# A change to a kernel

A Trainium2 kernel in Tile. Each change is traced through the code before it is run; then its result is given, and at the end why.

## The inputs

From the reference program:

~~~python
D_MODEL = 1024
BATCH = 1
SEQ = 1024
DEPTH = 1
CTX_LEN = 256
GRID_W = 64
D_MIX = D_MODEL
W_A = D_MIX // 4
W_B = D_MIX // 4
W_C = D_MIX // 4
W_D = D_MIX - W_A - W_B - W_C
MLSTM_HEADS = 4
MLSTM_HD = W_A // MLSTM_HEADS
MLSTM_CHUNK = 64
SGU_GROUPS = 4
SGU_GD = W_B // SGU_GROUPS
SGU_CHUNK = 128
CONV_WIDTH = 31
CONV_PAD = CONV_WIDTH // 2
S5_P = 16
S5_GROUPS = W_D // S5_P
S5_N = 64
D_FF = -(-8 * D_MODEL // (3 * 256)) * 256
ALPHA = (2 * DEPTH) ** 0.25
BETA = (8 * DEPTH) ** -0.25
LN_EPS = 1e-5
OFF_B = 4 * W_A + 4 * MLSTM_HEADS
OFF_C = OFF_B + 2 * W_B
OFF_D = OFF_C + 2 * W_C
P_IN = OFF_D + W_D
kernel_name = 'hybrid_parallel_mlstm_sgu_conv_s5_dit'
_first_inputs = setup_inputs
_narrow_inputs = setup_inputs
~~~

The reference program's inputs, by name, type and shape:

~~~text
x: float32 [1, 1024, 1024]
c: float32 [1, 1024]
ctx: float32 [1, 256, 1024]
c_ctx: float32 [1024]
w_mod: float32 [1, 1024, 6144]
b_mod: float32 [1, 6144]
w_in: float32 [1, 1024, 2320]
mlstm_gate_bias: float32 [1, 16]
mlstm_norm_w: float32 [1, 256]
sgu_ln_w: float32 [1, 256]
sgu_ln_b: float32 [1, 256]
sgu_w: float32 [1, 4, 128, 128]
sgu_b: float32 [1, 4, 128]
conv_w: float32 [1, 31, 256]
conv_b: float32 [1, 256]
conv_ln_w: float32 [1, 256]
conv_ln_b: float32 [1, 256]
s5_a_re: float32 [1, 2, 16, 64]
s5_a_im: float32 [1, 2, 16, 64]
s5_log_dt: float32 [1, 2, 16]
s5_b_re: float32 [1, 16, 64, 16]
s5_b_im: float32 [1, 16, 64, 16]
s5_c_re: float32 [1, 16, 16, 64]
s5_c_im: float32 [1, 16, 16, 64]
s5_d: float32 [1, 256]
s5_glu_w: float32 [1, 256, 256]
s5_glu_b: float32 [1, 256]
w_out: float32 [1, 1024, 1024]
ln1_w: float32 [1, 1024]
ln1_b: float32 [1, 1024]
w_ffn_in: float32 [1, 1024, 5632]
w_ffn_out: float32 [1, 2816, 1024]
ln2_w: float32 [1, 1024]
ln2_b: float32 [1, 1024]
~~~

## The kernel

This version passes the check below. Parts that the changes do not touch are left out, as marked.

~~~python
import itertools
import math
from contextlib import ExitStack
import numpy as np
import concourse.bass as bass
import concourse.tile as tile
from concourse import mybir
F32 = mybir.dt.float32
F32R = mybir.dt.float32r
I32 = mybir.dt.int32
AF = mybir.ActivationFunctionType
ALU = mybir.AluOpType
MUL, ADD, SUB, MAX, MIN = ALU.mult, ALU.add, ALU.subtract, ALU.max, ALU.min
MAGIC = 12582912.0
def bc(ap, shape):
    return ap.to_broadcast(shape)
class Env:
    pass
class Slices:
    def __init__(self, t):
        self.t, self.o = t, 0
    def __call__(self, shape, rows=128):
        n = 1
        for s in shape:
            n *= s
        x = self.t[0:rows, self.o:self.o + n]
        self.o += n
        assert self.o <= self.t.shape[1]
        if len(shape) == 2:
            x = x.rearrange("p (a b) -> p a b", b=shape[1])
        elif len(shape) == 3:
            x = x.rearrange("p (a b c) -> p a b c", b=shape[1], c=shape[2])
        return x
# ... lines 34 to 50 left out
def s5_pre(e, pool, tab):
    nc = e.nc
    v, a, pe = nc.vector, nc.scalar, nc.tensor
    S = Env()
    par = pool.tile([128, 568], F32, name="s5par")
# ... lines 56 to 59 left out
    cut, cut2 = (Slices(pool.tile([128, 1280], F32, name="s5U", tag="s5U", bufs=2)) for _ in range(2))
# ... lines 61 to 63 left out
    def t16(n, keep=False):
        return pool.tile(C16, F32, name=n) if keep else cut([16])
# ... lines 66 to 77 left out
    v.tensor_scalar(ph, ph, inv, None, op0=MUL)
    hi, lo = t16("s5hi"), t16("s5lo")
    v.tensor_scalar(hi, ph, 3072.0, 3072.0, op0=ADD, op1=SUB)
    v.tensor_tensor(lo, ph, hi, op=SUB)
    S.hi8, S.lo8 = t16("s5hi8", True), t16("s5lo8", True)
    f8 = t16("s5f8")
# ... lines 84 to 88 left out
    PS = [128, 16, 9]
# ... lines 90 to 95 left out
    v.tensor_tensor(f, f, n, op=SUB)
    v.tensor_tensor(n, lidx, bc(lo[:, :, None], PS), op=MUL)
    v.tensor_tensor(f, f, n, op=ADD)
    a.activation(s1, f, AF.Sin, scale=math.pi)
    a.activation(s2, f, AF.Sin, scale=math.pi / 2)
    S.pr, S.pi = pool.tile(PS, F32, name="s5pr"), pool.tile(PS, F32, name="s5pi")
# ... lines 102 to 128 left out
    S.Bb = pool.tile([128, 2, 2, 8, 16], F32, name="s5Bb")
    BS = [128, 8, 16]
    tb = pool.tile([128, 8, 16], F32, name="s5tb", tag="s5TT")
# ... lines 132 to 140 left out
    S.dd = pool.tile([32, 8, 16], F32, name="s5dd")
    v.tensor_tensor(S.dd, bc(dsk[:, :, None], [32, 8, 16]), bc(e.dl16[0:32, None, :], [32, 8, 16]), op=MUL)
    return S
NP = 2
def s5_unit_tables(e, S, u, tp, wp):
# ... lines 146 to 148 left out
    WT = tp.tile([128, NP, 2, 2, 128], F32, name="s5W", tag="s5W")
    V = tp.tile([128, 2, 2, NP, 9, 16], F32, name="s5V", bufs=2)
    WS = [128, NP, 8, 16]
    VS = [128, NP, 9, 16]
    for d in range(2):
        dp = slice(d * 8 + P0, d * 8 + P0 + NP)
        pr, pi = S.pr[:, dp, :], S.pi[:, dp, :]
        if d == 0:
            prw, piw = pr[:, :, 7::-1], pi[:, :, 7::-1]
        else:
            prw, piw = pr[:, :, 0:8], pi[:, :, 0:8]
        prw, piw = bc(prw[:, :, :, None], WS), bc(piw[:, :, :, None], WS)
        Br, Bi = (bc(S.Bb[:, d, i, P0:P0 + NP, None, :], WS) for i in range(2))
        wr, wi, t1 = (wp.tile(WS, F32, name=f"s5{x}", tag=f"s5{x}") for x in ("S0", "S1", "tc"))
# ... lines 163 to 166 left out
        t2 = wp.tile(WS, F32, name="s5tc", tag="s5tc")
# ... lines 168 to 180 left out
        t1, t2 = (wp.tile(VS, F32, name=f"s5t{x}", tag=f"s5t{x}") for x in "ab")
# ... lines 182 to 184 left out
        t1, t2 = (wp.tile(VS, F32, name=f"s5t{x}", tag=f"s5t{x}") for x in "ab")
# ... lines 186 to 189 left out
    BD = e.mx.tile([128, 4, NP, 32], F32, name="cxn", tag="cxn")
# ... lines 191 to 194 left out
    TT = wp.tile([32, NP, 15, 16], F32, name="s5TT", tag="s5TT")
    for pp in range(NP // 2):
        ps = e.ps("b")
        for x in range(2):
            P = pp * 2 + x
# ... lines 200 to 211 left out
    dr = e.dram.tile([32, NP, 240], F32, name="s5dr")
    e.dma(dr, TT.rearrange("p P l q -> p P (l q)"))
    M = tp.tile([128, NP, 2, 128], F32, name="s5M", tag="s5M", bufs=2)
# ... lines 215 to 218 left out
    Ec = tp.tile([128, 2, NP, 160], F32, name="s5Ec")
    Es = tp.tile([128, 2, NP, 2, 160], F32, name="s5Es")
    for d in range(2):
        f, n = Es[:, d, :, 1], wp.tile([128, NP, 160], F32, name="s5ta", tag="s5ta")
# ... lines 223 to 238 left out
    T = Env()
    T.WT, T.V, T.M, T.Ec, T.Es = WT, V, M, Ec, Es
    return T
def s5_unit(e, S, T, u, U, Yg, wp):
# ... lines 243 to 246 left out
    for P in range(NP):
        SS = []
        for d in range(2):
            dp = d * 8 + P0 + P
            ps = e.ps("b")
            X = ps[:, 0:320].rearrange("p (r c) -> p r c", r=2)
# ... lines 253 to 256 left out
            t1, t2, s = (wp.tile([128, 2, 160], F32, name=f"s5{x}", tag=f"s5{x}") for x in ("r1", "r2", "sc"))
            Ec, Es = T.Ec[:, d, P, None, :], T.Es[:, d, P]
            if d:
                X = X[:, :, ::-1]
# ... lines 261 to 267 left out
            SD = wp.tile([128, 2, 128], F32, name=f"s5S{d}", tag=f"s5S{d}")
            q1, q2 = (wp.tile([128, 2, 128], F32, name=f"s5{x}", tag=f"s5{x}") for x in ("r2", "sc"))
            v.tensor_tensor(q1, t1[:, :, w], bc(Ec[:, :, w], [128, 2, 128]), op=MUL)
            v.tensor_tensor(q2, t1[:, :, w], Es[:, :, w], op=MUL)
            v.tensor_tensor(SD if d == 0 else SD[:, :, ::-1], q1, q2[:, ::-1], op=SUB)
            SS.append(SD)
        for d in range(2):
# ... lines 275 to 287 left out
def s5_out(e, Yg, y0, yT, gw, gb, wp):
# ... lines 289 to 296 left out
    for m in range(2):
        for half in range(2):
# ... lines 299 to 302 left out
            sg = wp.tile([128, 512], F32, name="s5sg", tag="s5M", bufs=2)
            a.activation(sg, ps, AF.Sigmoid, bias=gb[:, m:m + 1])
            v.tensor_tensor(yT[:, m, half * 512:(half + 1) * 512], y0[m][:, half * 512:(half + 1) * 512], sg, op=MUL)
NEG = -1.0e30
HO = (0, 2, 1, 3)
def mlstm_consts():
# ... lines 309 to 312 left out
    for b in (0, 64):
        for h in range(4):
            for i in range(10):
                r = b + h * 10 + i
                sel1[r, i] = 1
                sel2[r, i * 4 + HO.index(h)] = 1
                dl[r, HO.index(h)] = 1
                if i == 0:
                    rst[:, r] = NEG
# ... lines 322 to 325 left out
def mlstm_gates(e, Gk, page, kp):
    nc = e.nc
    v, a, pe = nc.vector, nc.scalar, nc.tensor
    G = Env()
    N = 104
# ... lines 331 to 342 left out
    IF = cut([2, 128])
# ... lines 344 to 347 left out
    I, F = IF[0:N, 0], IF[0:N, 1]
# ... lines 349 to 382 left out
    G.dec = kp.tile([128, 2, 2, 10], F32, name="mdec")
# ... lines 384 to 389 left out
    Q = cut([3, 128])
    nc.gpsimd.memset(Q, 0.0)
    hl = kp.tile([128, 4, 128], F32R, name="mhl", tag="mD", bufs=3)
    hi, lo, nh, nl = (hl[0:N, i] for i in range(4))
    v.tensor_copy(hi, av)
    v.tensor_tensor(lo, av, hi.bitcast(F32), op=SUB)
    v.tensor_scalar(nh, A, -1.0, None, op0=MUL)
    v.scalar_tensor_tensor(nl, A, -1.0, nh.bitcast(F32), op0=MUL, op1=SUB)
    G.AL, G.R = [], []
    for d in range(2):
        q = slice(d * 64, d * 64 + 40)
        R = (lambda x: x) if d == 0 else (lambda x: x[:, ::-1])
# ... lines 402 to 404 left out
        AL = kp.tile([128, 128], F32R, name=f"mAL{d}")
        RR = kp.tile([128, 4, 128], F32R, name=f"mR{d}")
        nc.gpsimd.memset(AL.bitcast(F32), 0.0)
        nc.gpsimd.memset(RR.bitcast(F32), 0.0)
        for x, (s1, s2) in enumerate(((hi, nh), (lo, nl))):
            o = slice(x * 64, x * 64 + 40)
            v.tensor_copy(R(AL[o]), s1[q].bitcast(F32))
            src = s2[q].bitcast(F32)
            src = src if d == 0 else src[:, ::-1]
            v.tensor_tensor(RR[o], bc(src[:, None, :], [40, 4, 128]), bc(e.dl4[q, :, None], [40, 4, 128]), op=MUL)
        G.AL.append(AL)
# ... lines 416 to 419 left out
    G.TW = kp.tile([128, 3, 2, 40], F32, name="mTW")
    for d in range(2):
        pv = ps[:, 0:3 * N].rearrange("p (i n) -> p i n", i=3)[:, :, d * 64:d * 64 + 40]
        if d == 0:
            a.activation(G.TW[:, :, d], pv, AF.Exp)
        else:
            pv, tv = (x.rearrange("p i (h c) -> p i h c", h=4) for x in (pv, G.TW[:, :, d]))
            for i in range(3):
# ... lines 428 to 430 left out
def mlstm_states(e, G, kxc, vxc, kT, vx, C, wp):
    nc = e.nc
    v, a, pe = nc.vector, nc.scalar, nc.tensor
    C0 = wp.tile([128, 2, 2, 65], F32, name="mC0", tag="mC0")
    def delta(ps, d, i, k, vv):
        if d:
            i = 1 - i if i < 2 else 11 - i
        ke = wp.tile([128, 4, 64], F32, name="mke", tag="mtmp", bufs=2)
        v.tensor_tensor(ke, k.rearrange("p (h k) -> p h k", h=4),
                        bc(G.TW[:, 0, d].rearrange("p (h c) -> p h c", h=4)[:, :, i:i + 1], [128, 4, 64]), op=MUL)
        for h in range(4):
            hh = h % 2
            pe.matmul(ps[hh * 64:hh * 64 + 64, h // 2, d, :], lhsT=ke[:, h, :], rhs=vv[:, h, :], start=True, stop=True)
    def bank():
        return e.ps("b")[:, 0:260].rearrange("p (r d x) -> p r d x", r=2, d=2)
    def step(o, prev, d, i, add):
        for r in range(2):
            v.scalar_tensor_tensor(o[:, r], prev[:, r], G.dec[:, r, d, i:i + 1], add[:, r], op0=MUL, op1=ADD)
    for i in range(2):
        ps = bank()
        for d in range(2):
            j = i if d == 0 else 1 - i
            delta(ps, d, i, kxc[:, j], vxc[:, j])
            if i == 0:
                v.tensor_copy(C0[:, :, d], ps[:, :, d])
            else:
                step(C[:, 7 * d, :, d], C0[:, :, d], d, i, ps[:, :, d])
    for c in range(8):
# ... lines 459 to 472 left out
def mlstm_chunk(e, G, c, qT, kT, vx, hb, wp):
# ... lines 474 to 476 left out
    S = [e.ps("a") for _ in range(2)]
    for r in range(2):
        for hh in range(2):
            q = slice(hh * 64, hh * 64 + 64)
            pe.matmul(S[hh][:, r * 128:(r + 1) * 128], lhsT=kT[q, r, tk], rhs=qT[q, r, tk], start=True, stop=True)
    step = lambda d: 2 + c if d == 0 else 9 - c
    D = []
    for d in range(2):
# ... lines 485 to 492 left out
        D.append(wp.tile([128, 4, 128], F32, name="mD", tag="mD", bufs=3))
        a.activation(D[d].rearrange("p h t -> p (h t)"), ps, AF.Exp)
    for d in range(2):
        for hh in range(2):
            P = D[d][:, hh * 2:hh * 2 + 2]
            v.tensor_tensor(P, S[hh][:, 0:256].rearrange("p (r t) -> p r t", r=2), P, op=MUL)
    tmp = wp.tile([128, 2, 4, 65], F32, name="mtmp", tag="mtmp", bufs=2)
    I = [e.ps("a") for _ in range(2)]
# ... lines 501 to 514 left out
    r = wp.tile([128, 2, 2, 2], F32, name="mr")
# ... lines 516 to 520 left out
    t2 = wp.tile([128, 8, 64], F32, name="mt2", tag="mD", bufs=3)
# ... lines 522 to 524 left out
def mlstm_norm(e, hb, sq, c0, nw, sig, yT, wp, NC=4):
    nc = e.nc
    v, a, pe = nc.vector, nc.scalar, nc.tensor
    K = NC * 4
    X = hb.rearrange("p c h d -> p (c h) d")
    mu = wp.tile([128, K], F32, name="mmu")
# ... lines 531 to 545 left out
def sgu_consts(e, lnb, bsb, wsT, B):
    v, a, pe = e.nc.vector, e.nc.scalar, e.nc.tensor
    ps = e.ps("c")
    for g in range(4):
        pe.matmul(ps[(g % 2) * 64:(g % 2) * 64 + 64, (g // 2) * 128:(g // 2 + 1) * 128],
                  lhsT=bc(e.one, [128, 64]), rhs=wsT[:, g, :], start=True, stop=True)
    for j in range(2):
        v.scalar_tensor_tensor(B[:, j], ps[:, j * 128:(j + 1) * 128], lnb[:, j:j + 1], bsb[:, j], op0=MUL, op1=ADD)
def ln_stats(e, srcs, wp, tag, n):
    v = e.nc.vector
    st = wp.tile([128, len(srcs), 6], F32, name=f"{tag}st")
    mv = wp.tile([128, len(srcs), 2], F32, name=f"{tag}mv")
    for i, s in enumerate(srcs):
        v.bn_stats(st[:, i], s)
        v.bn_aggr(mv[:, i], st[:, i])
    e.nc.scalar.activation(mv[:, :, 1], mv[:, :, 1], AF.Sqrt, bias=e.eps)
    v.reciprocal(mv[:, :, 1], mv[:, :, 1])
    v.scalar_tensor_tensor(mv[:, :, 0], mv[:, :, 0], -1.0, mv[:, :, 1], op0=MUL, op1=MUL)
    return mv
def sgu_norm(e, gv, c0, wp):
    mv = ln_stats(e, [gv[:, c0 + i] for i in range(4)], wp, "g", 256)
    for i in range(4):
        g = gv[:, c0 + i]
        e.nc.scalar.activation(g, g, AF.Identity, scale=mv[:, i, 1:2], bias=mv[:, i, 0:1])
def sgu_mix(e, vn, h, wsT, B, lnw, yT, wp):
    v, pe = e.nc.vector, e.nc.tensor
    for j in range(2):
# ... lines 573 to 578 left out
        t = wp.tile([128, 4, 128], F32, name="gwl", tag="gwl")
# ... lines 580 to 583 left out
def conv_sums(e, wc, ws):
    v = e.nc.vector
    v.tensor_tensor(ws[:, :, 0:15], wc[:, :, 0:30:2], wc[:, :, 1:31:2], op=ADD)
    v.tensor_copy(ws[:, :, 15], wc[:, :, 30])
def conv_taps(e, ap, j, wc, ws, bcol, p0, p1):
# ... lines 589 to 599 left out
    for k in range(16):
        o = xo[:, :, 0:32] if k == 15 else p1
        v.scalar_tensor_tensor(o, xo[:, :, k:k + 32], ws[:, j, k:k + 1], p1, op0=MUL, op1=ADD if k else SUB)
def conv_norm(e, x, y, q, lnw, lnb, wp):
    v, a, pe = e.nc.vector, e.nc.scalar, e.nc.tensor
# ... lines 605 to 611 left out
    xn = wp.tile([128, 2, 256], F32, name="cxn")
# ... lines 613 to 621 left out
D = 1024
DFF = 2816
NFF = DFF // 128
ALPHA = 2.0 ** 0.25
PASSES = ((0, 0), (0, 1), (1, 0))
CST = (("ident", 128), ("jrow", 160), ("dl16", 16), ("dl4", 4), ("rst", 104),
       ("sel1", 10), ("sel2", 40), ("maskf", 128), ("maskb", 128))
VEC = (("b1", "b_mod", 0, 16), ("b2", "b_mod", 16, 24), ("mnw", "mlstm_norm_w", 0, 2), ("glw", "sgu_ln_w", 0, 2),
       ("glb", "sgu_ln_b", 0, 2), ("cb", "conv_b", 0, 2), ("clw", "conv_ln_w", 0, 2), ("clb", "conv_ln_b", 0, 2),
       ("gb", "s5_glu_b", 0, 2), ("l1w", "ln1_w", 0, 8), ("l1b", "ln1_b", 0, 8))
TCOLS = tuple((n, c + b * 128) for n, c, nb in (("q", 0, 2), ("k", 256, 2), ("o", 768, 2), ("u", 1040, 2), ("ca", 1552, 2),
                                                ("cg", 1808, 2), ("d", 2064, 2)) for b in range(nb))
def layout(x):
# ... lines 635 to 638 left out
    g["cols"] = f(np.concatenate([kp(x["c"]), kp(x["c_ctx"])] + [kp(x[src][0])[:, k0:k0 + nk] for _, src, k0, nk in VEC]
                               + [np.tile(np.eye(32, 2, dtype=np.float32), (4, 1))], 1))
# ... lines 641 to 660 left out
    g["wo"] = f(x["w_out"][0].reshape(4, 2, 128, 2, 512).transpose(3, 0, 2, 1, 4))
    g["w2"] = f(x["w_ffn_out"][0].reshape(NFF // 2, 2, 128, 2, 512).transpose(1, 3, 2, 0, 4).reshape(4, 128, NFF // 2, 512))
    g["w2k"] = f(x["w_ffn_out"][0].reshape(NFF // 2, 2, 128, 2, 512).transpose(0, 2, 1, 3, 4).reshape(NFF // 2, 128, 4, 512))
    return g
def const_table():
    c = mlstm_consts()
    c["ident"] = np.eye(128, dtype=np.float32)
    c["jrow"] = np.tile(np.arange(160, dtype=np.float32), (128, 1))
    c["dl16"] = np.tile(np.eye(16, dtype=np.float32), (8, 1))
    return np.ascontiguousarray(np.concatenate([c[n] for n, _ in CST], 1))
ORDER = """ctx_v ctx_k conv_in.0 conv_in.1 conv_w val gates key states query chunk.0 chunk.3 chunk.2 sgu_v mod.0 chunk.1 sgu_w out_gate mod.1
norm.0 mod.2 chunk.4 norm.2 taps.1 sgu_u gate1 sgu.0 taps.0 conv_n.0 conv_n.1 chunk.5 chunk.6 chunk.7 sgu.1 norm.6 conv_n.2
conv_n.3 norm.4"""
def body(tc, A, out):
# ... lines 675 to 679 left out
    with st:
        cp = st.enter_context(tc.tile_pool(name="const", bufs=1))
        pg = st.enter_context(tc.tile_pool(name="pages", bufs=9))
        sg = st.enter_context(tc.tile_pool(name="stage", bufs=2))
        pp = st.enter_context(tc.tile_pool(name="psum", bufs=1, space=bass.MemoryType.PSUM))
        e.dram = st.enter_context(tc.tile_pool(name="dram", bufs=2, space=bass.MemoryType.DRAM))
        banks = {"mm": 3, "a": 2, "b": 2, "c": 1}
        e.ps = lambda tag: pp.tile([128, 512], F32, name=tag, tag=tag, bufs=banks[tag])
        ps_mm = lambda: e.ps("mm")
        page = lambda shape, dt=F32: pg.tile(shape, dt, name="pg", tag="pg")
        e.tmp = lambda shape, n: sg.tile(shape, F32, name=n, tag=n)
        ld = nc.sync.dma_start
        def e_dma(o, i, slow=False):
            if slow:
                return gp.dma_start(o, i, allow_slow_non_contiguous=True)
            return nc.sync.dma_start(o, i)
        e.dma = e_dma
        cols = cp.tile([128, 88], F32, name="cols")
        ld(cols, A["cols"])
        cst = cp.tile([128, sum(n for _, n in CST)], F32, name="cst")
# ... lines 700 to 704 left out
        oz = cp.tile([128, 3], F32, name="oz")
# ... lines 706 to 709 left out
        ccol = cp.tile([128, 16], F32, name="ccol")
# ... lines 711 to 717 left out
        mx = tc.alloc_tile_pool(name="mx", bufs=1, side="right")
        e.mx = mx
        s5 = tc.alloc_tile_pool(name="s5", bufs=1)
        modc = s5.tile([128, 16, 2], F32, name="modc")
        mc = modc.rearrange("p (a j) s -> p a j s", a=2)
        b1 = col["b1"].rearrange("p (a j) -> p a j", a=2)
        def wload(src, nk, width):
            raw = sg.tile([128, nk, width], F32, name="raw", tag="raw")
            ld(raw, src)
            return raw
        def quarter_slot(shape, dt):
            return sg.tile(shape, dt, name="whl", tag="whl", bufs=4)
        def split2(hi, lo, r):
            with tc.high_priority():
                a.copy(hi, r)
                v.tensor_tensor(lo, r, hi.bitcast(F32), op=SUB)
        def wsplit(raw, scale=None, pool_tag=None):
            nk, width = raw.shape[1:]
            if scale is not None:
                gp.tensor_tensor(raw, raw, scale, op=MUL)
            n = nk if pool_tag else nk // 2
            hls = []
            for k in range(0, nk, n):
                hl = (pool_tag or quarter_slot)([128, 2, n, width], F32R)
                split2(hl[:, 0], hl[:, 1], raw[:, k:k + n])
                hls.append(hl)
            return lambda wi, k: hls[k // n][:, wi, k % n]
        def wtile(src, nk, width, **kw_):
            return wsplit(wload(src, nk, width), **kw_)
# ... lines 747 to 749 left out
        def projT(W, halves, rhs, cps=None, mm=None, ks=range(8), acc=None, first=True, last=True):
            ps, cpt = acc or ({h: (mm or ps_mm)() for h in halves}, e.ps("a") if cps else None)
            for i, k in enumerate(ks):
                for n, (wi, hi) in enumerate(PASSES):
                    f = dict(start=(first and i == 0 and n == 0), stop=(last and i == len(ks) - 1 and n == 2))
                    for h in halves:
                        pe.matmul(ps[h], lhsT=W(wi, k), rhs=rhs(hi, h, k), **f)
                    if cps:
                        pe.matmul(cpt[:, 0:256], lhsT=W(wi, k), rhs=cps(hi, k), **f)
            return ps, cpt
        def projK(Ws, lhs, ps):
            for k in range(8):
                for n, (wi, hi) in enumerate(PASSES):
                    pe.matmul(ps, lhsT=lhs(hi, k), rhs=Ws[k // 4](wi, k % 4),
                              start=(k == 0 and n == 0), stop=(k == 7 and n == 2))
        hc = [page([128, 8, 256], F32R), mx.tile([128, 8, 256], F32R, name="yd", tag="yd")]
        H = [[None] * 4 for _ in range(2)]
        Hr = lambda hl, h, k: H[hl][k // 2][:, k % 2, h * 512:(h + 1) * 512]
        hcr = lambda hl, k: hc[hl][:, k]
        c32 = s5.tile([128, 8, 32], F32, name="c32", tag="s5M", bufs=2)
        v.memset(c32, 0.0)
        a.activation(c32[:, :, 0:2], cols[:, 0:16].rearrange("p (s k) -> p k s", s=2), AF.Silu)
        xs = mx.tile([128, 3, D], F32, name="xt", tag="ap")
        cx, ws, Wd = {}, {}, []
        def arrive(k):
            if k % 3 == 2:
                ws[k] = [s5.tile([128, 4, 256], F32, name="s5W", tag="s5W"), s5.tile([128, 4, 256], F32, name="s5V", bufs=2)]
            else:
                w = mx.tile([128, 8, 256], F32, name="vx", tag="vx") if k % 3 else s5.tile([128, 8, 256], F32, name="s5Yg", tag="s5Yg")
# ... lines 779 to 787 left out
            cx[k] = s5.tile([128, 256], F32, name=n, tag=n)
# ... lines 789 to 792 left out
        def mods(k):
            pm = e.ps("b")
            for n in range(2):
                for g in range(4):
                    pe.matmul(pm[g * 32:(g + 1) * 32, 0:256], lhsT=c32[:, n * 4 + g, :], rhs=ws[k][n][:, g],
                              start=(n == 0), stop=(n == 1))
            mrow[k] = e.tmp([128, 512], "hs")
            a.copy(mrow[k][:, 0:256], pm[:, 0:256])
        def modulate(k):
# ... lines 802 to 806 left out
            if k % 2 == 0:
                for hl in range(2):
                    H[hl][k // 2] = page([128, 2, D], F32R)
            for s_, x, hi, lo in ((0, xs[:, k % 3], H[0][k // 2][:, k % 2], H[1][k // 2][:, k % 2]),
                                  (1, cx[k], hc[0][:, k], hc[1][:, k])):
                a.activation(x, x, AF.Identity, scale=modc[:, 8 + k, s_:s_ + 1], bias=modc[:, k, s_:s_ + 1])
                a.copy(hi, x)
                v.tensor_tensor(lo, x, hi.bitcast(F32), op=SUB)
        acc = [(dict(enumerate(e.ps(t) for t in tags)), e.ps(c)) for tags, c in ((("mm", "mm"), "a"), (("mm", "a"), "c"))]
        zero = e.tmp([128, 512], "hs")
        gp.memset(zero, 0.0)
        pw = e.ps("b")
        def warm(n):
            for _ in range(n):
                pe.matmul(pw, lhsT=zero[:, 0:128], rhs=zero, start=True, stop=True)
        def products(b, k):
            projT(Wd[b], (0, 1), Hr, hcr, ks=(k,), acc=acc[b], first=(k == 0), last=(k == 7))
        with tc.manual_schedule():
            for k in range(3):
                arrive(k)
# ... lines 827 to 847 left out
        S = s5_pre(e, s5, A["s5p"])
# ... lines 849 to 852 left out
        kxc = mx.tile([128, 2, 256], F32, name="kxc", tag="kxc")
        vxc = mx.tile([128, 2, 4, 65], F32, name="vxc", tag="vxc")
        Gk = cp.tile([128, 10, 16], F32, name="Gk")
        gbias = cp.tile([128, 16], F32, name="gbias")
        gp.dma_start(gbias, A["mlstm_gate_bias"].to_broadcast([128, 16]))
        wvg = lambda: [wtile(A["wv"][kh], 4, 272) for kh in range(2)]
        def evac_vg(ps, vdst, j):
            a.copy(vdst[:, :, 0:64], ps[:, 0:256].rearrange("p (h x) -> p h x", h=4))
            gp_ones(vdst)
            v.tensor_tensor(Gk[:, j], ps[:, 256:272], gbias, op=ADD)
        def gp_ones(vdst):
            gp.memset(vdst[:, :, 64:65], 1.0)
        def mod_acc(acc, wt, c0):
            n = acc.shape[-1]
            for k in range(8):
                w = wt()
                ld(w, wm[k * 128:(k + 1) * 128, c0:c0 + n])
                if k:
                    v.scalar_tensor_tensor(acc, w, ccol[:, k:k + 1], acc, op0=MUL, op1=ADD)
                else:
                    v.tensor_scalar(acc, w, ccol[:, k:k + 1], None, op0=MUL)
        m2c = cp.tile([128, 24], F32, name="m2c")
        def mod_late(groups, acc_, wt, tag):
            for i in groups:
                acc = acc_()
                mod_acc(acc, wt, (4 + i) * 512)
                ps = e.ps(tag)
                for j in range(4):
                    pe.matmul(ps[:, j:j + 1], lhsT=acc[:, j * 128:(j + 1) * 128], rhs=e.one, start=True, stop=True)
                v.tensor_tensor(m2c[:, i * 4:i * 4 + 4], ps[:, 0:4], col["b2"][:, i * 4:i * 4 + 4], op=ADD)
        U = []
        zd = e.dram.tile([2, 128, 8, 192], F32, name="zd")
        for b in range(2):
            zs = s5.tile([128, 8, 160], F32, name="s5zs", tag=("s5Yg", "s5V")[b], bufs=b + 1)
# ... lines 887 to 892 left out
            Ub = s5.tile([128, 8, 192], F32, name="s5U", bufs=2)
# ... lines 894 to 897 left out
        Yg = s5.tile([128, 8, 256], F32, name="s5Yg", tag="s5Yg")
        NU = 8 // NP
        T = T0
        for u in range(NU):
            s5_unit(e, S, T, u, Ug, Yg, s5)
            if u < NU - 1:
                T = s5_unit_tables(e, S, u + 1, s5, s5)
        gw = s5.tile([128, 2, 256], F32, name="s5gw", tag="s5TT")
        gp.dma_start(gw, A["s5_glu_w"][0].rearrange("(k p) m -> p k m", p=128))
        y["d"] = mx.tile([128, 2, 1024], F32, name="yd", tag="yd")
        s5_out(e, Yg, [s5.tile([128, 1024], F32, name="s5U", bufs=2) for _ in range(2)], y["d"], gw, col["gb"], s5)
        s5.release()
        step = {}
        def do(f):
            step[f.__name__] = f
            return f
        X = Env()
        @do
        def ctx_k():
            Wk = [wtile(A["wk"][kh], 4, 256) for kh in range(2)]
            for j in range(2):
                ps = ps_mm()
                projK(Wk, ctxl(j), ps[:, 0:256])
                a.activation(kxc[:, j], ps[:, 0:256], AF.Copy, scale=0.125)
        @do
        def ctx_v():
            Wv = wvg()
            for j in range(2):
                ps = ps_mm()
                projK(Wv, ctxl(j), ps[:, 0:272])
                evac_vg(ps, vxc[:, j], j)
        ap = mx.tile([128, 2, 16, 96], F32, name="ap", tag="ap")
        gp.memset(ap, 0.0)
        y["c"] = ap.rearrange("p j r t -> p j (r t)")[:, :, 0:D]
        def conv_in(j):
            ps, _ = projT(wtile(wT["ca"][j], 8, 128), (0, 1), Hr)
            for h in range(2):
                a.copy(ap[:, j, h * 8:h * 8 + 8, 15:79], ps[h].rearrange("p (r t) -> p r t", t=64))
            ps, _ = projT(wtile(wT["cg"][j], 8, 128), (0, 1), Hr)
            for h in range(2):
                th = e.tmp([128, 512], "hs").rearrange("p (r t) -> p r t", t=64)
                w_ = ap[:, j, h * 8:h * 8 + 8, 15:79]
                with tc.high_priority():
                    a.activation(th, ps[h].rearrange("p (r t) -> p r t", t=64), AF.Tanh, scale=0.5)
                    v.scalar_tensor_tensor(w_, th, 1.0, w_, op0=ADD, op1=MUL)
        @do
        def conv_w():
            X.wc = mx.tile([128, 2, 31], F32, name="wc")
            gp.dma_start(X.wc, A["conv_t"])
            tc.keep_in_program_order(v.tensor_scalar(X.wc, X.wc, 0.5, None, op0=MUL))
            X.wcs = mx.tile([128, 2, 16], F32, name="wcs")
            conv_sums(e, X.wc, X.wcs)
        @do
        def val():
            X.vx = mx.tile([128, 8, 4, 65], F32, name="vx", tag="vx")
            Wv = wvg()
            for j in range(8):
                ps = ps_mm()
                projK(Wv, lat(j), ps[:, 0:272])
                evac_vg(ps, X.vx[:, j], 2 + j)
        def latT(o, name, func, **kw_):
            for b in range(2):
                ps, _ = projT(wtile(wT[name][b], 8, 128), (0, 1), Hr)
                for h in range(2):
                    a.activation(o[:, b, h * 512:(h + 1) * 512], ps[h], func, **kw_)
            return o
        pg2 = st.enter_context(tc.tile_pool(name="pages2", bufs=4, reuse_waits="tile"))
        page2 = lambda shape, dt=F32: pg2.tile(shape, dt, name="pg2", tag="pg2")
        mp = tc.alloc_tile_pool(name="mixers", bufs=1, side="right", reuse_waits="tile")
        @do
        def gates():
            cr = mp.tile([128, 434], F32R, name="cr")
            v.tensor_copy(cr[:, 0:128], e.ident)
            v.tensor_copy(cr[:, 128:434], cst[:, off["sel1"].start:off["maskb"].stop])
            e.identr, e.sel1, e.sel2 = cr[:, 0:128], cr[:, 128:138], cr[:, 138:178]
            e.mask = cr[:, 178:434].rearrange("p (d t) -> p d t", d=2)
            X.G = mlstm_gates(e, Gk, mp.tile([128, 2080], F32, name="mC", tag="mC"), mp)
        @do
        def key():
            X.kT = latT(page([128, 2, 1024]), "k", AF.Copy, scale=0.125)
        @do
        def states():
            C = mp.tile([128, 8, 2, 2, 65], F32, name="mC", tag="mC")
            mlstm_states(e, X.G, kxc, vxc, X.kT, X.vx, C, mp)
            X.hb = C.rearrange("p c r d x -> p c (r d) x")[:, :, :, 0:64]
        @do
        def query():
            X.qT = latT(page2([128, 2, 1024]), "q", AF.Copy)
        @do
        def out_gate():
            y["a"] = latT(page2([128, 2, 1024]), "o", AF.Sigmoid)
        def chunk(c):
            mlstm_chunk(e, X.G, c, X.qT, X.kT, X.vx[:, c], X.hb[:, c], mp)
        def norm(c):
            mlstm_norm(e, X.hb[:, c:c + 2], mp.tile([128, 8, 64], F32, name="msq", tag="mD", bufs=3), c, col["mnw"],
                       y["a"], y["a"], mp, NC=2)
        mq = iter(range(99))
        def mod(i):
            mod_late(range(i, i + 1), lambda: mx.tile([128, 512], F32, name="macc", tag="kxc"),
                     lambda: mx.tile([128, 512], F32, name="mw", tag=("vxc", "mw")[next(mq) % 2]), "c")
        @do
        def sgu_u():
            y["b"] = latT(page2([128, 2, 1024]), "u", AF.Gelu_apprx_tanh)
        @do
        def sgu_v():
            X.gv = page2([128, 8, 256])
            Wb = [wtile(A["wb"][kh], 4, 256) for kh in range(2)]
            for j2 in range(4):
                ps = ps_mm()
                for i in range(2):
                    projK(Wb, lat(j2 * 2 + i), ps[:, i * 256:(i + 1) * 256])
                a.activation(X.gv[:, j2 * 2:j2 * 2 + 2].rearrange("p i x -> p (i x)"), ps, AF.Gelu_apprx_tanh)
        @do
        def gate1():
            g1d = page([128, 2, D])
            X.g1 = g1d[:, 1]
            for i in range(8):
                v.tensor_scalar(g1d[:, 0, i * 128:(i + 1) * 128], e.ident, m2c[:, i:i + 1], None, op0=MUL)
            for c in range(2):
                cs_ = slice(c * 512, (c + 1) * 512)
                ps = ps_mm()
                pe.matmul(ps, lhsT=bc(e.one, [128, 128]), rhs=g1d[:, 0, cs_], start=True, stop=True)
                a.copy(X.g1[:, cs_], ps)
        @do
        def sgu_w():
            X.wsT, X.B = mp.tile([128, 4, 128], F32, name="gw"), mp.tile([128, 2, 128], F32, name="gbs", tag="mC0")
            gp.dma_start(X.wsT, A["sgu_wt"])
            gp.dma_start(X.B, A["sgu_bb"])
            sgu_consts(e, col["glb"], X.B, X.wsT, X.B)
        def sgu_half(hf):
            sgu_norm(e, X.gv, hf * 4, mp)
            sgu_mix(e, X.gv, hf, X.wsT, X.B, col["glw"], y["b"], mp)
        def taps(j):
            conv_taps(e, ap[:, j], j, X.wc, X.wcs, col["cb"], mx.tile([128, 16, 33], F32, name="cp0"),
                      mx.tile([128, 16, 32], F32, name="cxn", tag="cxn"))
        def conv_n(q):
            conv_norm(e, ap, y["c"], q, col["clw"], col["clb"], mx)
        def run(order):
            for n in order.split():
                if n in step:
                    step[n]()
                else:
                    f, i = n.rsplit(".", 1)
                    dict(conv_in=conv_in, chunk=chunk, norm=norm, mod=mod, sgu=sgu_half, taps=taps, conv_n=conv_n)[f](int(i))
        run(ORDER)
        sh2, sc2 = (m2c[:, i * 8:(i + 1) * 8] for i in (1, 2))
        s2, b2 = (cp.tile([128, 8], F32, name=n) for n in ("s2", "b2"))
        lns = cp.tile([128, 8, 14], F32, name="Gk", tag="Gk")
        def stats(t):
            st6, mv = lns[:, t, 0:12], lns[:, t, 12:14]
            v.bn_aggr(mv, st6)
            v.tensor_scalar(mv[:, 1:2], mv[:, 1:2], 1e-5, None, op0=ADD)
            a.activation(mv[:, 1:2], mv[:, 1:2], AF.Sqrt)
            v.reciprocal(mv[:, 1:2], mv[:, 1:2])
            return mv
        def layer_norm(r, t, dst):
            mv = stats(t)
            v.tensor_scalar(mv[:, 0:1], mv[:, 0:1], mv[:, 1:2], -1.0, op0=MUL, op1=MUL)
            a.activation(dst, r, AF.Identity, scale=mv[:, 1:2], bias=mv[:, 0:1])
        XN = []
        H2 = [[[None, None], [None, None]] for _ in range(2)]
        Yr = lambda hl, h, k: Y[hl][h][k // 4][:, k % 4]
        H2r = lambda hl, h, k: H2[hl][h][k // 4][:, k % 4]
        Y = [[[None, None], [None, None]] for _ in range(2)]
        KORD = (6, 7, 2, 3, 4, 5, 0, 1)
        def out_proj(half):
            for kk in (1, 0):
                for hl in range(2):
                    Y[hl][half][kk] = page([128, 4, 512], F32R)
                for n, i0 in ((("d", 2), ("c", 0)) if kk else (("b", 2), ("a", 0))):
                    src = y[n][:, :, half * 512:(half + 1) * 512]
                    hi, lo = (Y[hl][half][kk][:, i0:i0 + 2] for hl in range(2))
                    a.copy(hi, src)
                    v.tensor_tensor(lo, src, hi.bitcast(F32), op=SUB)
            for i in range(2):
                XN.append((page, page2)[half]([128, 2, D]))
                ld(XN[-1], A["x"][0, half * 512 + i * 256:half * 512 + (i + 1) * 256].rearrange("(i p) d -> p i d", p=128))
            for c in range(2):
                cs_ = slice(c * 512, (c + 1) * 512)
                Ws = {kk: wtile(A["wo"][c, kk], 2, 512, pool_tag=tag) for kk, tag in ((3, None), (1, None), (2, page), (0, page))}
                for t in range(4):
                    ps = ps_mm()
                    for i, k in enumerate(KORD):
                        for n, (wi, hi) in enumerate(PASSES):
                            pe.matmul(ps, lhsT=Yr(hi, half, k)[:, t * 128:(t + 1) * 128], rhs=Ws[k // 2](wi, k % 2),
                                      start=(i + n == 0), stop=(i == 7 and n == 2))
                    x_ = XN[half * 2 + t // 2][:, t % 2, cs_]
                    t_ = e.tmp([128, 512], "hs")
                    v.tensor_tensor(t_, ps, X.g1[:, cs_], op=MUL)
                    v.scalar_tensor_tensor(x_, x_, ALPHA, t_, op0=MUL, op1=ADD)
        def ln1(half, new):
            for t in range(half * 4, half * 4 + 4):
                xn = XN[t // 2][:, t % 2]
                for c in range(2):
                    v.bn_stats(lns[:, t, c * 6:c * 6 + 6], xn[:, c * 512:(c + 1) * 512])
                layer_norm(xn, t, xn)
            for k in range(8):
                if k % 4 == 0:
                    for hl in range(2):
                        H2[hl][half][k // 4] = new[k // 4]([128, 4, 512], F32R)
                ps = e.ps("ab"[k % 2])
                for i in range(4):
                    tt = half * 4 + i
                    pe.transpose(ps[:, i * 128:(i + 1) * 128], XN[tt // 2][:, tt % 2, k * 128:(k + 1) * 128], e.ident)
                hi, lo = (H2[hl][half][k // 4][:, k % 4] for hl in range(2))
                t_ = e.tmp([128, 512], "hs")
                a.activation(hi, ps, AF.Identity, scale=s2[:, k:k + 1], bias=b2[:, k:k + 1])
                a.activation(t_, ps, AF.Identity, scale=s2[:, k:k + 1], bias=b2[:, k:k + 1])
                v.tensor_tensor(lo, t_, hi.bitcast(F32), op=SUB)
        out_proj(0)
        mw = mx.tile([128, 4, 512], F32, name="vx", tag="vx")
        ms = iter(range(32))
        ma = iter(("kxc", "vxc") * 2)
        mod_late(range(3, 6), lambda: mx.tile([128, 512], F32, name="macc", tag=next(ma)), lambda: mw[:, next(ms) % 4], "c")
        v.scalar_tensor_tensor(s2, sc2, 1.0, col["l1w"], op0=ADD, op1=MUL)
        v.scalar_tensor_tensor(b2, sc2, 1.0, col["l1b"], op0=ADD, op1=MUL)
        v.tensor_tensor(b2, b2, sh2, op=ADD)
        out_proj(1)
        ln1(0, (page, page2))
        mp.release()
        mx.release()
        pg3 = st.enter_context(tc.tile_pool(name="pages3", bufs=8, side="right", reuse_waits="tile"))
        page3 = lambda shape, dt=F32: pg3.tile(shape, dt, name="pg3", tag="pg3")
        def residual(half, buf):
            ab = buf([128, 2, D])
            ld(ab[:, 0], A["ln1_w"].to_broadcast([128, D]))
            ld(ab[:, 1], A["ln1_b"].to_broadcast([128, D]))
            for t in range(half * 2, half * 2 + 2):
                for i in range(2):
                    x = XN[t][:, i]
                    v.scalar_tensor_tensor(x, x, ALPHA, ab[:, 0], op0=MUL, op1=MUL)
                    v.scalar_tensor_tensor(x, ab[:, 1], ALPHA, x, op0=MUL, op1=ADD)
        ln1(1, (page3, page3))
        residual(0, page)
        g2 = pg3.tile([128, D], F32, name="g2", tag="g2", bufs=1)
        wk = [None]
        def wpage():
            if wk[0] is None:
                wk[0] = page3([128, 2, D])
                return wk[0][:, 0]
            w, wk[0] = wk[0][:, 1], None
            return w
        mod_acc(g2, wpage, 5 * D)
        brow = page3([1, D])
        ld(brow, A["b_mod"][:, 5 * D:6 * D])
        v.tensor_tensor(g2[0:1], g2[0:1], brow, op=ADD)
        pss = [e.ps("a") for _ in range(2)]
        for j in range(2):
            pe.matmul(pss[j], lhsT=bc(e.one, [128, 128]), rhs=g2[:, j * 512:(j + 1) * 512], start=True, stop=True)
        for j in range(2):
            a.copy(g2[:, j * 512:(j + 1) * 512], pss[j])
        def gate_up(i, Wg, Wu, s, halves):
            pg_, _ = projT(Wg, halves, H2r)
            for h in halves:
                a.activation(s[:, i, h], pg_[h], AF.Silu)
            pu, _ = projT(Wu, halves, H2r, mm=lambda: e.ps("b"))
            for h in halves:
                v.tensor_tensor(s[:, i, h], pu[h], s[:, i, h], op=MUL)
        def gate_up_w(f, **kw_):
            return [wtile(A["w1"][o + f], 8, 128, **kw_) for o in (0, NFF)]
        quarter = lambda h, k: [H2[hl][h][k] for hl in range(2)]
        def b_sums():
            B = {"11": quarter(0, 0), "21": quarter(0, 1), "22": quarter(1, 1)}
            B12 = quarter(1, 0)
            def less(r, x, y=None):
                v.tensor_tensor(r, x[0].bitcast(F32), y[0].bitcast(F32) if y else r, op=SUB)
                v.tensor_tensor(r, r, x[1].bitcast(F32), op=ADD)
                if y:
                    v.tensor_tensor(r, r, y[1].bitcast(F32), op=SUB)
            def parts(r, tag):
                x = [tag([128, 4, 512], F32R) for _ in range(2)]
                a.copy(x[0], r)
                v.tensor_tensor(x[1], r, x[0].bitcast(F32), op=SUB)
                return x
            r = page([128, 4, 512])
            less(r, B["22"], B12)
            B["T3"] = parts(r, page3)
            yield B
            r = page([128, 4, 512])
            less(r, B12, B["11"])
            B["T1"] = parts(r, page3)
            yield
            less(r, B["22"])
            B["T2"] = parts(r, page3)
            less(r, B["21"])
            yield
            B["T4"] = parts(r, page)
            yield
        def a_sums(f):
            r0, r1 = (wload(A["w1"][f + i], 8, 128) for i in range(2))
            lo, hi = slice(0, 4), slice(4, 8)
            def parts(r):
                x = quarter_slot([128, 2, 4, 128], F32R)
                split2(x[:, 0], x[:, 1], r)
                return x
            yield parts(r0[:, lo])
            v.tensor_tensor(r1[:, lo], r1[:, lo], r1[:, hi], op=ADD)
            v.tensor_tensor(r0[:, lo], r1[:, lo], r0[:, lo], op=SUB)
            yield parts(r0[:, lo])
            yield parts(r0[:, hi])
            yield parts(r1[:, lo])
            v.tensor_tensor(r1[:, lo], r1[:, hi], r0[:, lo], op=SUB)
            yield parts(r1[:, lo])
            v.tensor_tensor(r0[:, hi], r0[:, hi], r0[:, lo], op=SUB)
            yield parts(r0[:, hi])
            yield parts(r1[:, hi])
        def strassen(f, B, out, spare, use):
            Ws = list(a_sums(f))
            def product(b, ps, first=True):
                W = Ws.pop(0)
                for k in range(4):
                    for n, (wi, hi) in enumerate(PASSES):
                        pe.matmul(ps, lhsT=W[:, wi, k, :], rhs=B[b][hi][:, k], start=(first and k + n == 0), stop=(k == 3 and n == 2),
                                  skip_group_check=True)
            def add(o, x, ps):
                with tc.high_priority():
                    v.tensor_tensor(o, x, ps, op=ADD)
            X, Y = e.ps("mm"), e.ps("a")
            product("11", X)
            u2 = e.tmp([128, 512], "hs")
            with tc.high_priority():
                a.copy(u2, X)
            product("T2", Y)
            add(u2, u2, Y)
            product("21", X, False)
            use(0, 0, X)
            Z = e.ps("b")
            product("T1", Z)
            vv = e.tmp([128, 512], "hs")
            add(vv, u2, Z)
            W_ = e.ps("mm")
            product("T3", W_)
            o = out(1, 1, None)
            add(o, vv, W_)
            use(1, 1, o)
            Q = e.ps("a")
            product("22", Q)
            o = out(0, 1, vv)
            add(o, vv, Q)
            use(0, 1, o)
            product("T4", W_, False)
            o = out(1, 0, u2)
            add(o, u2, W_)
            use(1, 0, o)
        def gate_up2(f, B, s, between):
            def gate(i, h, c):
                a.activation(s[:, i, h], c, AF.Silu)
            def up(i, h, c):
                v.tensor_tensor(s[:, i, h], c, s[:, i, h], op=MUL)
            def slot(i, h, spare):
                return pg3.tile([128, 512], F32, name="c12", tag="c12", bufs=1) if spare is None else spare
            strassen(f, B, lambda i, h, spare: s[:, i, h], None, gate)
            between()
            strassen(NFF + f, B, slot, None, up)
        gd = e.dram.tile([8, 128, NFF // 2, 512], F32, name="gd", bufs=1)
        td = e.dram.tile([4, 128, NFF // 2, 512], F32, name="td", bufs=1)
        def w2_sums(k):
            X = page([128, 4, 512])
            ld(X, A["w2k"][k])
            v.tensor_tensor(X[:, 3], X[:, 3], X[:, 1], op=SUB)
            v.tensor_tensor(X[:, 1], X[:, 1], X[:, 0], op=SUB)
            v.tensor_tensor(X[:, 0], X[:, 3], X[:, 0], op=ADD)
            v.tensor_tensor(X[:, 2], X[:, 2], X[:, 0], op=SUB)
            ld(td[:, :, k].rearrange("m p c -> p m c"), X)
        def spill(f, s):
            k = f // 2
            S = page([128, 4, 512])
            v.tensor_tensor(S[:, 0], s[:, 0, 1], s[:, 1, 1], op=ADD)
            v.tensor_tensor(S[:, 1], s[:, 0, 0], s[:, 0, 1], op=SUB)
            v.tensor_tensor(S[:, 2], S[:, 0], s[:, 0, 0], op=SUB)
            v.tensor_tensor(S[:, 3], s[:, 1, 0], S[:, 2], op=SUB)
            ld(gd[0:4, :, k].rearrange("m p c -> p m c"), s.rearrange("p i h c -> p (i h) c"))
            ld(gd[4:8, :, k].rearrange("m p c -> p m c"), S)
        pair = lambda: page([128, 2, 2, 512])
        Ws = [gate_up_w(0), gate_up_w(1, pool_tag=page)]
        s = pair()
        for h in range(2):
            for i in range(2):
                gate_up(i, *Ws[i], s, (h,))
        residual(1, page3)
        sums = b_sums()
        B = next(sums)
        spill(0, s)
        s = pair()
        for i in range(2):
            gate_up(i, *gate_up_w(2 + i), s, (0, 1))
            next(sums)
        spill(2, s)
        next(sums)
        for f in range(4, NFF, 2):
            s = pair()
            gate_up2(f, B, s, lambda: [w2_sums(k) for k in ((f // 2 - 2,) if f < NFF - 4 else (f // 2 - 2, f // 2))])
            spill(f, s)
        NK = NFF // 2
        ring = itertools.cycle((page, page3, page, page3, page3))
        def weights(b, k, n):
            r = sg.tile([128, n, 512], F32, name="raw", tag="raw")
            src = td[("T2", "T1", "T4", "T3").index(b)] if b[0] == "T" else A["w2"][("11", "12", "21", "22").index(b)]
            ld(r, src[:, k:k + n])
            return r
        def operands(m, b, k, n):
            get = next(ring)
            out_ = []
            x = sg.tile([128, n, 512], F32, name="whl", tag="whl", bufs=4)
            ld(x, gd[m, :, k:k + n])
            for r in (x, weights(b, k, n)):
                hl = get([128, 2, n, 512], F32R)
                split2(hl[:, 0], hl[:, 1], r)
                out_.append(hl)
            return out_
        CH = [(k, min(2, NK - k)) for k in range(0, NK, 2)]
        def mms(ps, ops, k0, n, ts, first):
            Ag, Bg = ops
            for k in range(n):
                for m, (wi, hi) in enumerate(PASSES):
                    for t in ts:
                        pe.matmul(ps[t], lhsT=Ag[:, hi, k, t * 128:(t + 1) * 128], rhs=Bg[:, wi, k],
                                  start=(first and k0 + k + m == 0), stop=(k0 + k == NK - 1 and m == 2), skip_group_check=True)
        def product2(m, b, ps, first=True):
            for k, n in CH:
                mms(ps, operands(m, b, k, n), k, n, range(4), first)
        P = lambda: [e.ps(t) for t in ("mm", "mm", "mm", "c")]
        Q = lambda: [e.ps(t) for t in ("a", "a", "b", "b")]
        col_ = [slice(c * 512, (c + 1) * 512) for c in range(2)]
        row = lambda t: XN[t // 2][:, t % 2]
        stat = cp.tile([128, 8, 4], F32, name="Gk", tag="Gk")
        def scaled(z, x, c):
            v.tensor_tensor(z, x, g2[:, col_[c]], op=MUL)
            return z
        def gather(t, c, ps):
            with tc.high_priority():
                r = row(t)[:, col_[c]]
                v.scalar_tensor_tensor(r, r, 1.0, scaled(e.tmp([128, 512], "hs"), ps, c), op0=MUL, op1=ADD, accum_out=stat[:, t, c:c + 1])
        def add_row(t, c, z):
            r = row(t)[:, col_[c]]
            v.tensor_tensor(r, r, z, op=ADD)
        def ln2(t, last=False):
            r = row(t)
            mean, rstd = stat[:, t, 2:3], stat[:, t, 3:4]
            v.tensor_scalar(mean, stat[:, t, 0:1], stat[:, t, 1:2], -1.0 / D, op0=ADD, op1=MUL)
            a.activation(sq[:, t % 2], r, AF.Square, bias=mean, accum_out=rstd)
            v.tensor_scalar(rstd, rstd, 1.0 / D, 1e-5, op0=MUL, op1=ADD)
            a.activation(rstd, rstd, AF.Sqrt)
            v.reciprocal(rstd, rstd)
            for cs_ in (slice(0, 512), slice(512, D)) if last else (slice(0, D),):
                v.scalar_tensor_tensor(r[:, cs_], r[:, cs_], mean, l2[:, 0, cs_], op0=ADD, op1=MUL)
                v.scalar_tensor_tensor(r[:, cs_], r[:, cs_], rstd, l2[:, 1, cs_], op0=MUL, op1=ADD)
                ld(out[0, t * 128:(t + 1) * 128, cs_], r[:, cs_])
        p, q = P(), Q()
        product2(0, "11", p)
        x1 = page2([128, 4, 512])
        for t in range(4):
            a.copy(x1[:, t], p[t])
        product2(6, "T2", q)
        u2 = page2([128, 4, 512])
        for t in range(4):
            v.tensor_tensor(u2[:, t], x1[:, t], q[t], op=ADD)
            add_row(4 + t, 0, scaled(x1[:, t], u2[:, t], 0))
        product2(2, "21", p, False)
        for t in range(4):
            gather(t, 0, p[t])
        q = Q()
        product2(4, "T1", q)
        for t in range(4):
            v.tensor_tensor(u2[:, t], u2[:, t], q[t], op=ADD)
            z = scaled(x1[:, t], u2[:, t], 1)
            add_row(t, 1, z)
            add_row(4 + t, 1, z)
        p = P()
        product2(7, "22", p)
        l2, sq = page([128, 2, D]), page2([128, 2, D])
        ld(l2[:, 0], A["ln2_w"].to_broadcast([128, D]))
        ld(l2[:, 1], A["ln2_b"].to_broadcast([128, D]))
        for t in range(4):
            gather(t, 1, p[t])
            ln2(t)
        q = Q()
        product2(5, "T3", q)
        for t in range(4):
            gather(4 + t, 1, q[t])
        O = [operands(3, "T4", k, n) for k, n in CH]
        for (k, n), o in list(zip(CH, O))[:2]:
            mms(q, o, k, n, range(4), False)
        for t in range(4):
            for (k, n), o in list(zip(CH, O))[2:]:
                mms(q, o, k, n, (t,), False)
            gather(4 + t, 0, q[t])
            ln2(4 + t, t == 3)
_OUTS = [((1, 1024, 1024), 'float32')]
def kernel(**inputs):
    import concourse.bacc as _bacc
    from concourse.bass_utils import run_bass_kernel_spmd as _run
    nc = _bacc.Bacc("TRN2", target_bir_lowering=False, num_devices=1)
    arrays, aps = {}, {}
    given = layout(inputs)
    for name, x in given.items():
        arrays[f"in_{name}_dram"] = x
        aps[name] = nc.dram_tensor(f"in_{name}_dram", x.shape, mybir.dt.from_np(x.dtype), kind="ExternalInput").ap()
    shape, dtype = _OUTS[0]
    out = nc.dram_tensor("out_0_dram", shape, mybir.dt.from_np(np.dtype(dtype)), kind="ExternalOutput").ap()
    with tile.TileContext(nc) as tc:
        body(tc, aps, out)
    r = _run(nc, [arrays], core_ids=[0])
    return r.results[0]["out_0_dram"]
~~~

## The check

Each version is built for the chip and then run in the instruction-level simulator with its race detector on. The run must end, and the outputs must be finite and agree with the reference within bounds. A version can fail by a data race, a semaphore race, a deadlock, NaN or inf, wrong values, a read of memory that it has not written, or a refusal by the build. The simulator fills memory that was never written with NaN and refuses most reads of bytes that still belong to an earlier tile. Tile gives a tile its slot at its first write; tiles of one tag take their slots in the order in which the code first writes them, while other ready work may be reordered; a deadlock over slots is found when the kernel is built.

## Change 1, to the kernel above

~~~diff
--- before.py
+++ after.py
@@ -1191,14 +1191,17 @@
                 split2(x[:, 0], x[:, 1], r)
                 return x
             yield parts(r0[:, lo])
-            v.tensor_tensor(r1[:, lo], r1[:, lo], r1[:, hi], op=ADD)
-            v.tensor_tensor(r0[:, lo], r1[:, lo], r0[:, lo], op=SUB)
+            with tc.high_priority():
+                v.tensor_tensor(r1[:, lo], r1[:, lo], r1[:, hi], op=ADD)
+                v.tensor_tensor(r0[:, lo], r1[:, lo], r0[:, lo], op=SUB)
             yield parts(r0[:, lo])
             yield parts(r0[:, hi])
             yield parts(r1[:, lo])
-            v.tensor_tensor(r1[:, lo], r1[:, hi], r0[:, lo], op=SUB)
+            with tc.high_priority():
+                v.tensor_tensor(r1[:, lo], r1[:, hi], r0[:, lo], op=SUB)
             yield parts(r1[:, lo])
-            v.tensor_tensor(r0[:, hi], r0[:, hi], r0[:, lo], op=SUB)
+            with tc.high_priority():
+                v.tensor_tensor(r0[:, hi], r0[:, hi], r0[:, lo], op=SUB)
             yield parts(r0[:, hi])
             yield parts(r1[:, hi])
         def strassen(f, B, out, spare, use):
@@ -1286,8 +1289,10 @@
         next(sums)
         for f in range(4, NFF, 2):
             s = pair()
-            gate_up2(f, B, s, lambda: [w2_sums(k) for k in ((f // 2 - 2,) if f < NFF - 4 else (f // 2 - 2, f // 2))])
+            gate_up2(f, B, s, lambda: w2_sums(f // 2 - 2))
             spill(f, s)
+            if f in (6, 6):
+                w2_sums((6, 6).index(f) + NFF // 2 - 2)
         NK = NFF // 2
         ring = itertools.cycle((page, page3, page, page3, page3))
         def weights(b, k, n):
@@ -1298,7 +1303,7 @@
         def operands(m, b, k, n):
             get = next(ring)
             out_ = []
-            x = sg.tile([128, n, 512], F32, name="whl", tag="whl", bufs=4)
+            x = page3([128, n, 512]) if (m, k) == (0, 0) else sg.tile([128, n, 512], F32, name="whl", tag="whl", bufs=4)
             ld(x, gd[m, :, k:k + n])
             for r in (x, weights(b, k, n)):
                 hl = get([128, 2, n, 512], F32R)
@@ -1314,7 +1319,7 @@
                         pe.matmul(ps[t], lhsT=Ag[:, hi, k, t * 128:(t + 1) * 128], rhs=Bg[:, wi, k],
                                   start=(first and k0 + k + m == 0), stop=(k0 + k == NK - 1 and m == 2), skip_group_check=True)
         def product2(m, b, ps, first=True):
-            for k, n in CH:
+            for k, n in [(0, 1)] + [(k, 2) for k in range(1, NK, 2)] if m == 0 else CH:
                 mms(ps, operands(m, b, k, n), k, n, range(4), first)
         P = lambda: [e.ps(t) for t in ("mm", "mm", "mm", "c")]
         Q = lambda: [e.ps(t) for t in ("a", "a", "b", "b")]
~~~

### Trace

**Step 1. The hunks, in order.**
- `a_sums`: four in-place VectorE operations on `r0`/`r1` (tag "raw" in `stage`) go inside `tc.high_priority()`. Operands are unchanged.
- The loop `for f in range(4, NFF, 2)`: `between` becomes `lambda: w2_sums(f // 2 - 2)`. After `spill(f, s)` a new `if f in (6, 6)` calls `w2_sums((6, 6).index(f) + NFF // 2 - 2)`. This touches tag "pg" and DRAM tile `td`, by index k.
- `operands`: for `(m, k) == (0, 0)`, `x` comes from `page3` (tag "pg3", 8 buffers) rather than from tag "whl".
- `product2`: for m == 0 the chunk list becomes `[(0, 1)]` followed by `(k, 2)` for k in `range(1, NK, 2)`.

**Step 2. The priority blocks.** Could raised priority let `v.tensor_tensor(r0[:, lo], r1[:, lo], r0[:, lo], op=SUB)` overwrite `r0[:, lo]` before the first `parts(r0[:, lo])` has read it? That `parts` call runs `split2`, whose `a.copy` and `v.tensor_tensor` read r = `r0[:, lo]` and are traced earlier. Tile records write-after-read on each tile's access history, and the scheduler's priority only chooses among ready instructions. The second block (`r1[:, lo] = r1[:, hi] - r0[:, lo]`) follows the read in `parts(r1[:, lo])` in the same way, and the third follows `parts(r0[:, hi])`.
All operands are float32 in SBUF on VectorE, as before. `split2` already opens the same context. The arithmetic order is kept by these dependencies, so values do not change.

**Step 3. The m == 0 chunk list.** `NFF = DFF // 128` = 22 and NK = 11. `range(1, 11, 2)` gives 1, 3, 5, 7, 9, so the chunks are (0,1), (1,2), (3,2), (5,2), (7,2), (9,2): k = 0, then 1-2, 3-4, 5-6, 7-8, 9-10. Eleven indices, each once.
In `mms`, start is `first and k0 + k + m == 0`, where the inner m is the pass number. It is true at chunk 0, k = 0, pass 0 for each t only. Stop is `k0 + k == NK - 1`; in the last chunk k0 = 9, k = 1 gives 10, so it is met.
The conditional expression binds as `([(0,1)] + [...]) if m == 0 else CH`, which is the intended reading. `CH` also has six entries, so `ring` advances six times for product 0 in both versions and its phase for later products is unchanged.

**Step 4. The `page3` tile for `x`.** The shape is [128, 1, 512] float32, 2 KiB per partition. Tag "pg3" slots are sized to the largest tile; [128, 4, 512] float32 takes 8 KiB, so the pool does not grow.
Can it starve for a slot? Late "pg3" holders are the T3, T1 and T2 parts (six tiles) and `B["22"]` = `quarter(1, 1)` (two). That is all eight slots. `B["22"]` and the T parts are last read by the final `strassen`, whose instructions do not depend on `gd` loads of `operands`. So slots come free after those products.
`x` is requested before the first ring `page3` operand, and its own readers are `split2`'s two instructions, writing a `page` tile. Does that `page` tile wait on something behind `x`? Its slots are freed by the last `s`, `S` and w2 pages, all ahead of it in code order. The wait chain runs backwards only, so no cycle appears.

**Step 5. Writer of `gd` for the first load.** `ld(x, gd[m, :, k:k + n])` with m = 0, k = 0, n = 1 reads what `spill(0, s)` wrote: `gd[0:4, :, 0]`. The other `gd` indices are written by `spill` for f = 0, 2, then 4 to 20, so f // 2 = 0 to 10. All eleven are covered. The change does not remove any spill.

**Step 6. Which k does `w2_sums` write?** `td` is allocated as `[4, 128, NFF // 2, 512]`, so k runs 0 to 10. The only write is `ld(td[:, :, k].rearrange("m p c -> p m c"), X)` inside `w2_sums(k)`.
Removed list, by hand: f = 4 gives k = 0; f = 16 gives 6; f = 18 is not below `NFF - 4` = 18, so it gives 7 and 9; f = 20 gives 8 and 10. Total: 0 to 10.
New lambda: f = 4 gives 0, f = 6 gives 1, f = 12 gives 4, f = 18 gives 7, f = 20 gives 8. Total: 0 to 8. The lambda reads `f` when called by `between()` inside the same trip, so late binding does no harm.
New extra call: `f in (6, 6)` is true for f = 6 alone. `(6, 6).index(6)` returns the first position, 0, and 0 + 11 - 2 = 9. So `w2_sums(9)` runs once. Position 1, which would give k = 10, cannot be returned by `index`, and no other f enters the block.
The total is 0 to 9. Index 10 of `td` gets no write.

**Step 7. Is `td[:, :, 10]` read?** `weights(b, k, n)` uses `td[...]` when `b[0] == "T"`, then `ld(r, src[:, k:k + n])`. `product2(6, "T2", q)` has m = 6 and so walks `CH`; its last entry is (10, min(2, 1)) = (10, 1). That loads `td[0][:, 10:11]`. Products "T1", "T3" and "T4" do the same with td[1], td[3] and td[2].
Could another line fill those bytes? `td` is named only in `w2_sums` and `weights`; `spill` writes `gd`. The left-out lines all precede the allocation of `td`, so none can write it. The read has no writer on any schedule.

**Step 8. What follows the read.** The bytes go into tag "raw", through `split2` into `hl`, then into matmuls accumulating in `q`, then `u2`, the residual rows and `out`. With the simulator's NaN fill, NaN would spread to the outputs if the load itself were let through. The first event is the DMA reading DRAM that was never written.

**Step 9. The `page` slot of the early call.** `w2_sums(9)` after `spill(6, s)` takes one `page` tile, loaded from `A["w2k"][9]` and stored to `td`. Its store frees the slot without later dependencies, so it adds no deadlock.

**Step 10. Weighing.** The priority blocks, the chunk list and the new `x` buffer close. The duplicated tuple `(6, 6)` leaves k = 10 of `td` unwritten, and "T2" reads it first, on every schedule. The forecast is a read of never-written memory; the alternative label is NaN, should the check only meet the fill value downstream.

Verdict before the run: it reads memory that it has not written, or goes out of bounds (chance of passing: 2 in 100).

### Result

The version produced NaN or inf.

~~~text
NonfiniteError: td_4992 has 65536 nan elements, 100%
~~~

## Trying a fix

Steps 6 and 7 found this fault: `td_4992` is the DRAM tile `td`, and 65536 = 128 * 512 is the slice `td[0][:, 10:11]` loaded for "T2", all NaN. The repair must give `w2_sums(10)` its own trip; a distinct second tuple entry does so.

~~~diff
--- before.py
+++ after.py
@@ -1292,6 +1292,6 @@
             gate_up2(f, B, s, lambda: w2_sums(f // 2 - 2))
             spill(f, s)
-            if f in (6, 6):
-                w2_sums((6, 6).index(f) + NFF // 2 - 2)
+            if f in (6, 8):
+                w2_sums((6, 8).index(f) + NFF // 2 - 2)
         NK = NFF // 2
         ring = itertools.cycle((page, page3, page, page3, page3))
~~~

The lambda writes k = 0 to 8, the trip f = 6 writes 9 and the trip f = 8 now writes 10, so all eleven indices of `td` have one writer. The new call takes one more transient `page` tile after `spill(8, s)`, in the pattern that f = 6 already built with. The remaining risk is a second fault, in the changed product 0 or in slot order, that the NaN stopped the run from reaching. Chance of passing: 93 in 100.

The patched version passed the check.

The pass confirms the cause; the patch cures the fault, adds no order and gives up no part of the change. Two readings need correcting. `w2_sums(10)` needs a call, not a trip of its own: before the change it shared the trip f = 20 with `w2_sums(8)`. "slot order": a deadlock over slots is found when the kernel is built, and the failing version had been built, so its NaN could not hide one; only the added call was new to the build. No hunk was tested alone, and the patched version was not run on a chip.

## Why change 1 failed

The rule comes from the code: every index of `td` that `weights` loads needs a call of `w2_sums` with that index. The simulator's stated NaN fill exposes an index without one. Before the change, the lambda's pair `(f // 2 - 2, f // 2)` at f = 18 and f = 20 supplied the last two.

On a chip (not run) the T products would use whatever bytes lie there instead of the weight sums, so harm follows from the code.

The trace in hindsight. The cause was right: step 6 decided it by evaluating `index` and listing the indices written, and step 7 found the readers. The label was misjudged. Step 10 kept NaN for the case that the check only met the fill value downstream; the message is a NaN report, yet it names `td` itself, at the unwritten source.

The other counts recompute: NK = 11, six chunks in both lists, eleven spill indices, eight held "pg3" slots. No step leaned on left-out lines beyond noting, correctly, that they precede `td`.

The first result settled how the unwritten slice is reported, and that the build found no slot deadlock. The patched version's pass adds that the priority blocks, the `page3` tile and the new chunk list of steps 2 to 4, kept as they were, ran to the end with right values. It also bears out step 9 for the early call at f = 6, whose twin at f = 8 takes its `page` tile in the same way.

To carry over. When calls that fill a buffer by index are moved to other trips of a loop, list every index written by hand, evaluating `index` on repeated entries, and compare with every index read later.
